# Start-up semaphore waits across the Pool, Act, DVE and PE streams, with the first trips of the mixer and gather/scatter loops taken out of their loops

A Trainium2 kernel in raw Bass, reviewed for correctness before it was run.

## The reference

~~~python
import jax
import jax.numpy as jnp
from jax import lax
import numpy as np
D_MODEL = 1024
BATCH = 1
SEQ = 1024
DEPTH = 1
GRID_W = 64
CTX_LEN = 256
N_MIXERS = 2
N_LAYERS_A = (DEPTH + N_MIXERS - 1) // N_MIXERS
N_LAYERS_B = DEPTH // N_MIXERS
N_MOD = 6
EPS = 1e-6
DIRECTIONS = (False, True)
D_RNN = 1280
RG_BLOCKS = 10
RG_BLOCK = D_RNN // RG_BLOCKS
RG_C = 8.0
CONV_W = 4
CONV_LEFT = 2
HG_HEADS = 8
HG_DK = 128
HG_WIDTH = HG_HEADS * HG_DK
HG_CHUNK = 64
HG_GROUPS = 5
N_EXPERTS = 16
CAPACITY_FACTOR = 2
EXPERT_FF = 2048
kernel_name = 'hybrid_rglru_hgrn2_ecmoe_dit'
def rms_norm(x, g):
    xf = x.astype(jnp.float32)
    y = xf * lax.rsqrt(jnp.mean(xf * xf, axis=-1, keepdims=True) + EPS)
    return (y * g.astype(jnp.float32)).astype(x.dtype)
def modulate(x, shift, scale):
    return x * (1.0 + scale) + shift
def centred_dwconv(u, w, b):
    length = u.shape[-2]
    pad = [(0, 0)] * (u.ndim - 2) + [(CONV_LEFT, CONV_W - 1 - CONV_LEFT), (0, 0)]
    up = jnp.pad(u, pad)
    return b + sum(w[j] * up[..., j:j + length, :] for j in range(CONV_W))
def _scan_combine(left, right):
    a_l, h_l = left
    a_r, h_r = right
    return a_l * a_r, a_r * h_l + h_r
def diag_scan(a, b, h0, reverse):
    first = -1 if reverse else 0
    b = b.at[:, first].add(a[:, first] * h0)
    _, h = lax.associative_scan(_scan_combine, (a, b), reverse=reverse, axis=1)
    return h
def diag_final_state(log_a, b, reverse):
    if reverse:
        log_a, b = jnp.flip(log_a, 1), jnp.flip(b, 1)
    cum = jnp.cumsum(log_a, axis=1)
    return jnp.sum(jnp.exp(cum[:, -1:] - cum) * b, axis=1)
def rglru_coeffs(u, w_a, b_a, w_x, b_x, lam):
    bsz, length, _ = u.shape
    ub = u.reshape(bsz, length, RG_BLOCKS, RG_BLOCK)
    r = jax.nn.sigmoid(jnp.einsum('blnc,ncd->blnd', ub, w_a).reshape(bsz, length, D_RNN) + b_a)
    i = jax.nn.sigmoid(jnp.einsum('blnc,ncd->blnd', ub, w_x).reshape(bsz, length, D_RNN) + b_x)
    log_a = -RG_C * r * jax.nn.softplus(-lam)
    b = jnp.sqrt(-jnp.expm1(2.0 * log_a)) * (i * u)
    return log_a, b
def rglru_mixer(h_ctx, h_lat, rows, w_in, conv_w, conv_b, w_a, b_a, w_x, b_x, lam, w_out, need_ctx_out):
    f32 = jnp.float32
    bsz, seq, _ = h_lat.shape
    z_lat = (h_lat @ w_in).astype(f32)
    g_lat = z_lat[..., :D_RNN]
    u_lat = centred_dwconv(z_lat[..., D_RNN:].reshape(bsz, rows, GRID_W, D_RNN), conv_w, conv_b)
    u_lat = u_lat.reshape(bsz, seq, D_RNN)
    u_ctx = centred_dwconv((h_ctx @ w_in[:, D_RNN:]).astype(f32), conv_w, conv_b)
    h0 = jnp.zeros((bsz, D_RNN), f32)
    y_lat = 0.0
    y_ctx = 0.0
    for d, reverse in enumerate(DIRECTIONS):
        la_c, b_c = rglru_coeffs(u_ctx, w_a[d], b_a[d], w_x[d], b_x[d], lam[d])
        if need_ctx_out:
            hc = diag_scan(jnp.exp(la_c), b_c, h0, reverse)
            y_ctx = y_ctx + hc
            h_end = hc[:, 0] if reverse else hc[:, -1]
        else:
            h_end = diag_final_state(la_c, b_c, reverse)
        la_l, b_l = rglru_coeffs(u_lat, w_a[d], b_a[d], w_x[d], b_x[d], lam[d])
        y_lat = y_lat + diag_scan(jnp.exp(la_l), b_l, h_end, reverse)
    out_lat = (jax.nn.gelu(g_lat) * y_lat).astype(h_lat.dtype) @ w_out
    if not need_ctx_out:
        return None, out_lat
    g_ctx = (h_ctx @ w_in[:, :D_RNN]).astype(f32)
    out_ctx = (jax.nn.gelu(g_ctx) * y_ctx).astype(h_ctx.dtype) @ w_out
    return out_ctx, out_lat
def hgrn2_chunkwise(q, k, v, log_f, s0):
    bsz, length, nh, dk = q.shape
    n = length // HG_CHUNK
    rs = lambda t: t.reshape(bsz, n, HG_CHUNK, nh, t.shape[-1])
    q, k, v, log_f = rs(q), rs(k), rs(v), rs(log_f)
    cum = jnp.cumsum(log_f, axis=2)
    tot = cum[:, :, -1]
    q_in = q * jnp.exp(cum)
    k_in = k * jnp.exp(-cum)
    k_end = k * jnp.exp(tot[:, :, None] - cum)
    tril = jnp.tril(jnp.ones((HG_CHUNK, HG_CHUNK), bool))
    att = jnp.where(tril, jnp.einsum('bnthk,bnshk->bnhts', q_in, k_in), 0.0)
    o = jnp.einsum('bnhts,bnshv->bnthv', att, v)
    ds = jnp.einsum('bnshk,bnshv->bnhkv', k_end, v)
    def step(s, xs):
        dec, d_s = xs
        return dec[..., None] * s + d_s, s
    s_end, s_prev = lax.scan(step, s0, (jnp.moveaxis(jnp.exp(tot), 1, 0), jnp.moveaxis(ds, 1, 0)))
    o = o + jnp.einsum('bnthk,bnhkv->bnthv', q_in, jnp.moveaxis(s_prev, 0, 1))
    return o.reshape(bsz, length, nh, v.shape[-1]), s_end
def hgrn2_dir(q, k, v, log_f, s0, reverse):
    if reverse:
        q, k, v, log_f = jnp.flip(q, 1), jnp.flip(k, 1), jnp.flip(v, 1), jnp.flip(log_f, 1)
    o, s_end = hgrn2_chunkwise(q, k, v, log_f, s0)
    return (jnp.flip(o, 1) if reverse else o), s_end
def hgrn2_final_state(k, v, log_f, reverse):
    if reverse:
        k, v, log_f = jnp.flip(k, 1), jnp.flip(v, 1), jnp.flip(log_f, 1)
    cum = jnp.cumsum(log_f, axis=1)
    return jnp.einsum('blhk,blhv->bhkv', k * jnp.exp(cum[:, -1:] - cum), v)
def hgrn2_mixer(h_ctx, h_lat, w_in, lb, norm_g, w_out, need_ctx_out):
    f32 = jnp.float32
    W = HG_WIDTH
    heads = lambda t: t.reshape(t.shape[0], t.shape[1], HG_HEADS, HG_DK)
    grp = lambda z, off, g: z[..., g * W - off:(g + 1) * W - off]
    def forget(zf, lb_d):
        f = lb_d + (1.0 - lb_d) * jax.nn.sigmoid(zf)
        return heads(jnp.log(f)), heads((1.0 - lb_d) * jax.nn.sigmoid(-zf))
    def readout(o, g, dtype):
        of = o * lax.rsqrt(jnp.mean(o * o, axis=-1, keepdims=True) + EPS) * norm_g.reshape(HG_HEADS, HG_DK)
        of = of.reshape(o.shape[0], o.shape[1], W) * jax.nn.silu(g)
        return of.astype(dtype) @ w_out
    z = (h_lat @ w_in).astype(f32)
    q_l, i_l = heads(jax.nn.silu(grp(z, 0, 0))), heads(grp(z, 0, 1))
    off = 0 if need_ctx_out else W
    zc = (h_ctx @ w_in[:, off:(HG_GROUPS * W if need_ctx_out else 4 * W)]).astype(f32)
    i_c = heads(grp(zc, off, 1))
    bsz = h_lat.shape[0]
    s0 = jnp.zeros((bsz, HG_HEADS, HG_DK, HG_DK), f32)
    if need_ctx_out:
        q_c = heads(jax.nn.silu(grp(zc, off, 0)))
    o_lat = 0.0
    o_ctx = 0.0
    for d, reverse in enumerate(DIRECTIONS):
        lf_c, k_c = forget(grp(zc, off, 2 + d), lb[d])
        if need_ctx_out:
            o_c, s_end = hgrn2_dir(q_c, k_c, i_c, lf_c, s0, reverse)
            o_ctx = o_ctx + o_c
        else:
            s_end = hgrn2_final_state(k_c, i_c, lf_c, reverse)
        lf_l, k_l = forget(grp(z, 0, 2 + d), lb[d])
        o_l, _ = hgrn2_dir(q_l, k_l, i_l, lf_l, s_end, reverse)
        o_lat = o_lat + o_l
    out_lat = readout(o_lat, grp(z, 0, 4), h_lat.dtype)
    if not need_ctx_out:
        return None, out_lat
    return readout(o_ctx, grp(zc, off, 4), h_ctx.dtype), out_lat
def expert_choice_ffn(h, w_router, w_gate, w_up, w_down):
    bsz, n, dm = h.shape
    cap = CAPACITY_FACTOR * n // N_EXPERTS
    aff = jax.nn.softmax((h @ w_router).astype(jnp.float32), axis=-1)
    gate, idx = lax.top_k(jnp.swapaxes(aff, 1, 2), cap)
    xg = jax.vmap(lambda hb, ib: hb[ib])(h, idx)
    hid = jax.nn.silu(jnp.einsum('becd,edf->becf', xg, w_gate)) * jnp.einsum('becd,edf->becf', xg, w_up)
    y = jnp.einsum('becf,efd->becd', hid, w_down) * gate[..., None].astype(h.dtype)
    return jax.vmap(lambda yb, ib: jnp.zeros((n, dm), yb.dtype).at[ib.reshape(-1)].add(yb.reshape(-1, dm)))(y, idx)
def setup_inputs(seed: int = 0) -> dict:
    key = jax.random.key(seed)
    ks = iter(jax.random.split(key, 32))
    nrm = lambda shape, scale: scale * jax.random.normal(next(ks), shape, jnp.float32)
    D = D_MODEL
    a_pow = jax.random.uniform(next(ks), (N_LAYERS_A, 2, D_RNN), jnp.float32, 0.9, 0.999)
    a_base = a_pow ** (1.0 / RG_C)
    a_lambda = jnp.log(a_base) - jnp.log1p(-a_base)
    return {
        'x': nrm((BATCH, SEQ, D), 1.0),
        'c': nrm((BATCH, D), 1.0),
        'ctx': nrm((BATCH, CTX_LEN, D), 1.0),
        'c_ctx': nrm((D,), 1.0),
        'ada_w': nrm((DEPTH, D, N_MOD * D), 0.5 * D ** -0.5),
        'ada_b': nrm((DEPTH, N_MOD * D), 0.01),
        'norm_mix_g': 1.0 + nrm((DEPTH, D), 0.02),
        'norm_ffn_g': 1.0 + nrm((DEPTH, D), 0.02),
        'final_g': 1.0 + nrm((D,), 0.02),
        'a_w_in': nrm((N_LAYERS_A, D, 2 * D_RNN), D ** -0.5),
        'a_conv_w': nrm((N_LAYERS_A, CONV_W, D_RNN), CONV_W ** -0.5),
        'a_conv_b': nrm((N_LAYERS_A, D_RNN), 0.01),
        'a_gate_wa': nrm((N_LAYERS_A, 2, RG_BLOCKS, RG_BLOCK, RG_BLOCK), RG_BLOCK ** -0.5),
        'a_gate_ba': nrm((N_LAYERS_A, 2, D_RNN), 0.01),
        'a_gate_wx': nrm((N_LAYERS_A, 2, RG_BLOCKS, RG_BLOCK, RG_BLOCK), RG_BLOCK ** -0.5),
        'a_gate_bx': nrm((N_LAYERS_A, 2, D_RNN), 0.01),
        'a_lambda': a_lambda,
        'a_w_out': nrm((N_LAYERS_A, D_RNN, D), D_RNN ** -0.5),
        'b_w_in': nrm((N_LAYERS_B, D, HG_GROUPS * HG_WIDTH), D ** -0.5),
        'b_lb_logits': nrm((2, DEPTH, HG_WIDTH), 0.1),
        'b_norm_g': 1.0 + nrm((N_LAYERS_B, HG_WIDTH), 0.02),
        'b_w_out': nrm((N_LAYERS_B, HG_WIDTH, D), HG_WIDTH ** -0.5),
        'router_w': nrm((DEPTH, D, N_EXPERTS), D ** -0.5),
        'exp_w_gate': nrm((DEPTH, N_EXPERTS, D, EXPERT_FF), D ** -0.5),
        'exp_w_up': nrm((DEPTH, N_EXPERTS, D, EXPERT_FF), D ** -0.5),
        'exp_w_down': nrm((DEPTH, N_EXPERTS, EXPERT_FF, D), EXPERT_FF ** -0.5),
    }
def reference(x, c, ctx, c_ctx, ada_w, ada_b, norm_mix_g, norm_ffn_g, final_g,
              a_w_in, a_conv_w, a_conv_b, a_gate_wa, a_gate_ba, a_gate_wx, a_gate_bx, a_lambda, a_w_out,
              b_w_in, b_lb_logits, b_norm_g, b_w_out,
              router_w, exp_w_gate, exp_w_up, exp_w_down):
    rows = x.shape[1] // GRID_W
    p = jax.nn.softmax(b_lb_logits.astype(jnp.float32), axis=1)
    lower_bounds = jnp.cumsum(p, axis=1) - p
    silu_c = jax.nn.silu(c)
    silu_cc = jax.nn.silu(c_ctx)
    for l in range(DEPTH):
        last = l == DEPTH - 1
        j = l // N_MIXERS
        mod = (silu_c @ ada_w[l] + ada_b[l]).reshape(x.shape[0], N_MOD, 1, D_MODEL)
        n_cm = 2 if last else N_MOD
        mod_c = (silu_cc @ ada_w[l, :, :n_cm * D_MODEL] + ada_b[l, :n_cm * D_MODEL]).reshape(n_cm, D_MODEL)
        h_lat = modulate(rms_norm(x, norm_mix_g[l]), mod[:, 0], mod[:, 1])
        h_ctx = modulate(rms_norm(ctx, norm_mix_g[l]), mod_c[0], mod_c[1])
        if l % N_MIXERS == 0:
            y_ctx, y_lat = rglru_mixer(h_ctx, h_lat, rows, a_w_in[j], a_conv_w[j], a_conv_b[j],
                                       a_gate_wa[j], a_gate_ba[j], a_gate_wx[j], a_gate_bx[j],
                                       a_lambda[j], a_w_out[j], not last)
        else:
            y_ctx, y_lat = hgrn2_mixer(h_ctx, h_lat, b_w_in[j], lower_bounds[:, l], b_norm_g[j],
                                       b_w_out[j], not last)
        x = x + mod[:, 2] * y_lat
        h = modulate(rms_norm(x, norm_ffn_g[l]), mod[:, 3], mod[:, 4])
        x = x + mod[:, 5] * expert_choice_ffn(h, router_w[l], exp_w_gate[l], exp_w_up[l], exp_w_down[l])
        if not last:
            ctx = ctx + mod_c[2] * y_ctx
            hc = modulate(rms_norm(ctx, norm_ffn_g[l]), mod_c[3], mod_c[4])
            ctx = ctx + mod_c[5] * expert_choice_ffn(hc, router_w[l], exp_w_gate[l], exp_w_up[l], exp_w_down[l])
    return rms_norm(x, final_g)
_drawn_inputs = setup_inputs
def setup_inputs(seed=0):
    import zlib
    import numpy as np
    out = dict(_drawn_inputs(seed))
    spreads = {}
    factors = {'norm_mix_g': 4.244,
     'norm_ffn_g': 8.0,
     'final_g': 2.927,
     'a_conv_b': 2.885,
     'a_gate_ba': 8.0,
     'a_gate_bx': 8.0}
    for name, (base, spread) in spreads.items():
        noise = np.random.default_rng([zlib.crc32(name.encode()), seed]).standard_normal(out[name].shape)
        drawn = base * np.exp(spread * noise) if base else spread * noise
        out[name] = jnp.asarray(drawn.astype(out[name].dtype))
    for name, factor in factors.items():
        out[name] = (out[name] * factor).astype(out[name].dtype)
    return out
~~~

## The kernel before

This version passed the check below.

Parts that the change does not touch are left out, as marked.

~~~python
import concourse.bass as bass
from concourse import mybir
F32 = mybir.dt.float32
F32R = mybir.dt.float32r
I32 = mybir.dt.int32
U32 = mybir.dt.uint32
ALU = mybir.AluOpType
ACT = mybir.ActivationFunctionType
AX = mybir.AxisListType
KB = 1024
def build(nc, x, c, ctx, c_ctx, ada_w, ada_b, norm_mix_g, norm_ffn_g, final_g, a_w_in, a_conv_w,
          a_conv_b, a_gate_wa, a_gate_ba, a_gate_wx, a_gate_bx, a_lambda, a_w_out, router_w,
          exp_w_gate, exp_w_up, exp_w_down, out):
    P = 128
    SEQ, D = x.shape[1:]
    CTX = ctx.shape[1]
    KD = D // P
    NT = SEQ // P
    NCT = CTX // P
    LEN = SEQ + CTX
    D_RNN = a_w_out.shape[1]
    NB = D_RNN // P
    GRID_W = 64
    ROWS = SEQ // GRID_W
    TAPS, CENTRE = 4, 2
    E = router_w.shape[2]
    CAP = 2 * SEQ // E
    FF = exp_w_gate.shape[3]
    HALF = 512
    NF = FF // HALF
    EPS = 1e-6
    RG_C = 8.0
    assert CAP == P and KD * LEN == NB * D and NF == 4
    SEGS = [(0, HALF), (HALF, HALF), (SEQ, CTX)]
# ... lines 35 to 68 left out
    SM = 203
# ... lines 70 to 102 left out
    NS = 6
# ... lines 104 to 120 left out
    psum = nc.alloc_psum_tensor("psum", [P, 8, HALF], F32)
    pu = psum[:, 0:3, :].rearrange("p b f -> p (b f)")
    bank = lambda b: psum[:, b, :]
    y_scr = nc.dram_tensor("y_scr", [2, NB, P, SEQ], F32).ap()
    x_scr = nc.dram_tensor("x_scr", [SEQ, D], F32).ap()
    n_scr = nc.dram_tensor("n_scr", [SEQ, D], F32).ap()
    mod_scr = nc.dram_tensor("mod_scr", [4 * D], F32).ap()
# ... lines 128 to 135 left out
    names = """small_loaded ident_ready ada_loaded_a ada_loaded_b vec_turned vec_ready
        silu_ready mod_rows_done mod_rows_ready mod_turned mod_col_ready softplus_step squares_done rms_done
        rstd_ready xn_ready x_turned hf_ready hT_h_ready hT_l_ready
        win_loaded win_h_ready win_l_ready u_done g_done gate_done conv_init conv_done u_h_ready
        u_l_ready gelu_done sig_done a_done t_done v_done q_done w_done s_done b_done scan_ctx
        scan_done y_sum y_done y_h_ready y_l_ready y_stored ada_chunk_loaded ada_done
        ada_out mod_stored wo_loaded wo_h_ready wo_l_ready late_loaded rows3_turned mod2_step
        yt_loaded_a yt_loaded_b xt_loaded_a xt_loaded_b proj_done gated_done x2_ready sq2_done
        rms2_done rstd2_ready xn2_ready xn_turned h2T_ready logits_done
        soft_step exp_done aff_turned aff_row_ready top_step top_turned chosen_ready
        id_ready first_id_ready gathered xg_turned xgT_ready xgT_h_ready xgT_l_ready part_h_ready part_l_ready
        chunk_used silu_done hid_ready hid_turned hidT_h_ready hidT_l_ready
        y_ready id2_ready scattered fin_g_loaded fin_sq fin_rms fin_rstd
        fin_ready fin_stored""".split()
    s = {n: nc.semaphore(n).__enter__() for n in names}
    raw_loaded = [nc.semaphore(f"raw_loaded{i}").__enter__() for i in range(NS)]
    x_loaded = [nc.semaphore(f"x_loaded{t}").__enter__() for t in range(NT + NCT)]
    fin_loaded = [nc.semaphore(f"fin_loaded{t}").__enter__() for t in range(NT)]
    x2_stored = [nc.semaphore(f"x2_stored{i}").__enter__() for i in range(2)]
    n_stored = [nc.semaphore(f"n_stored{i}").__enter__() for i in range(2)]
    PER_SLOT = 16 * NT // 2
    class S:
        pass
    S = S()
    S.__dict__.update(s)
    V_ADA, V_NM, V_NF, V_CB, V_BA, V_BX, V_LAM, V_C = 0, 16, 24, 32, 42, 62, 82, 102
    V_END = V_C + 2 * KD
# ... lines 163 to 185 left out
            order += [("d", f - 1, 0), ("d", f - 1, 1)]
    CH = len(order)
    assert CH % NS == 0
    at = {key: i for i, key in enumerate(order)}
    used = lambda e, key: e * CH + at[key] - 1
    gate_at = lambda e, f: used(e, ("g", f, 1))
    up_at = lambda e, f: used(e, ("u", f, 1))
    down_at = lambda e, f: used(e + 1 if f == NF - 1 else e, ("d", f, 1))
    two_before = lambda e, f: (e, f - 2) if f >= 2 else (e - 1, f - 2 + NF)
    with nc.Block() as block:
        @block.sync
        def _(sp):
            for dst, row, src, n in small:
                sp.dma_start(dst[row:row + n, :], src).then_inc(S.small_loaded, 16)
            def load_ada1(i):
                if i >= 2:
                    sp.wait_ge(S.mod_rows_done, i - 1)
                sp.dma_start(ada1[i % 2][:], ada_v[:, :, i * HALF:(i + 1) * HALF]).then_inc(ada_sem[i % 2], 16)
            def load_x(t):
# ... lines 205 to 226 left out
            load_ada2(0)
            def block_loads(n, ada=True):
                sp.wait_ge(S.win_h_ready, n)
                sp.wait_ge(S.win_l_ready, n)
                load_block(n)
                if ada:
                    load_ada2(n)
            with sp.Fori(1, N_ADA2) as n:
                block_loads(n)
            for n in range(N_ADA2, NB):
                block_loads(n, ada=False)
            for i in range(NB // 2):
# ... lines 239 to 244 left out
                sp.dma_start(win_raw[:].rearrange("p k f -> p (k f)").rearrange("p (n d) -> p n d", n=2),
                             wo_v[:, 2 * i:2 * i + 2, :]).then_inc(S.wo_loaded, 16)
            sp.wait_ge(S.mod_stored, 16 * N_ADA2)
            sp.wait_ge(S.y_l_ready, NB)
            sp.wait_ge(S.y_h_ready, NB)
            row_of = lambda ap: ap.rearrange("(o f) -> o f", o=1).broadcast_to((P, D))
# ... lines 251 to 253 left out
            sp.dma_start(router[:], router_w[0].rearrange("(k p) e -> p k e", p=P)).then_inc(S.late_loaded, 16)
            sp.wait_ge(S.y_stored, 32 * NB)
            def tile_loads(t, slot, j):
                if j is not None:
                    sp.wait_ge(S.proj_done, (t - 1) * 2)
                    sp.wait_ge(S.x2_ready, t - 1)
                cols = bass.ds(t * P, P)
                sem = [S.yt_loaded_a, S.yt_loaded_b][slot]
                sp.dma_start(yt_h[slot][:].bitcast(F32), y_scr[0].rearrange("n c t -> c n t")[:, :, cols]).then_inc(sem, 16)
                sp.dma_start(yt_l[slot][:].bitcast(F32), y_scr[1].rearrange("n c t -> c n t")[:, :, cols]).then_inc(sem, 16)
                sp.dma_start(xt[slot][:], x[0, cols, :]).then_inc([S.xt_loaded_a, S.xt_loaded_b][slot], 16)
            def tile_stores(t, slot):
# ... lines 266 to 271 left out
            tile_loads(1, 1, None)
            with sp.Fori(0, NT // 2 - 1) as j:
                for slot in range(2):
                    tile_stores(j * 2 + slot, slot)
                    tile_loads(j * 2 + slot + 2, slot, j)
            def load_chunk(e, i, first=False):
# ... lines 278 to 283 left out
                else:
                    src = (wg_v if kind == "g" else wu_v)[bass.ds(e, 1), :, 4 * half:4 * half + 4, f * HALF:(f + 1) * HALF]
                    dst = raw[slot][:].rearrange("p (k f) -> p k f", k=4)
                if not first:
                    sp.wait_ge(S.part_h_ready, e * CH + i - NS - 1)
                    sp.wait_ge(S.part_l_ready, e * CH + i - NS - 1)
                sp.dma_start(dst, src.rearrange("o p k f -> (o p) k f")).then_inc(raw_loaded[slot], 16)
            sp.wait_ge(S.wo_h_ready, NB // 2)
            sp.wait_ge(S.wo_l_ready, NB // 2)
            sp.wait_ge(S.gate_done, 12 * NB)
            for i in range(2, 2 + NS):
                load_chunk(0, i, first=True)
            for t in range(NT - 2, NT):
                tile_stores(t, t % 2)
            for i in range(2 + NS, CH):
                load_chunk(0, i)
            with sp.Fori(1, E) as e:
                for i in range(CH):
                    load_chunk(e, i)
# ... lines 303 to 305 left out
            sp.dma_start(fin_g[:], row_of(final_g)).then_inc(S.fin_g_loaded, 16)
            sp.wait_ge(S.scattered, 16 * E)
            for t in range(NT):
                sp.dma_start(fin_in[:, t, :], x_scr[t * P:(t + 1) * P, :]).then_inc(fin_loaded[t], 16)
# ... lines 310 to 317 left out
        def _(pool):
            nc.gpsimd.memset(ident[:], 0.0).then_inc(S.ident_ready, 1)
            nc.gpsimd.memset(eps[:], EPS)
            pool.wait_ge(S.ident_ready, 1)
            nc.gpsimd.affine_select(out=ident[:], in_=ident[:], compare_op=ALU.not_equal, fill=1.0, base=0,
                                    pattern=[[-1, P]], channel_multiplier=1).then_inc(S.ident_ready, 1)
            def mixer_block(n):
                for d in range(2):
                    pool.wait_ge(S.sig_done, n * 12 + 6 * d + 6)
                    nc.gpsimd.tensor_tensor(i_d[d][:], i_d[d][:], u[:], ALU.mult).then_inc(S.v_done, 1)
                for d in range(2):
                    pool.wait_ge(S.t_done, n * 2 + d + 1)
                    nc.gpsimd.tensor_tensor(r_d[d][:], a_d[d][:], a_d[d][:], ALU.mult).then_inc(S.q_done, 1)
                for part, (buf, ready) in enumerate(((y_h, S.y_h_ready), (y_l, S.y_l_ready))):
                    pool.wait_ge(ready, n + 1)
                    pool.dma_start(y_scr[part, bass.ds(n, 1)].rearrange("o c t -> (o c) t"), buf[:].bitcast(F32)).then_inc(S.y_stored, 16)
            def store_mod(n):
                pool.wait_ge(S.ada_out, n + 1)
                pool.dma_start(mod_scr[bass.ds(n * HALF, HALF)].rearrange("(o f) -> o f", o=1),
                               mod_out[:, 0, :]).then_inc(S.mod_stored, 16)
            with pool.Fori(0, N_ADA2) as n:
                store_mod(n)
                mixer_block(n)
            for n in range(N_ADA2, NB):
                mixer_block(n)
            def gather(e, id_sem, count):
                nc.gpsimd.tensor_copy(id_gather[:], tok_id[:, bass.ds(e, 1)]).then_inc(id_sem, 1)
                pool.wait_ge(S.ident_ready, 2)
                pool.wait_ge(id_sem, count)
                nc.gpsimd.indirect_dma_start(xg[:], None, n_scr, bass.IndirectOffsetOnAxis(ap=id_gather[:, 0:1], axis=0)
                                             ).then_inc(S.gathered, 16)
            def scatter(e, count):
                pool.wait_ge(S.scattered, e * 16)
                pool.wait_ge(S.y_ready, count * 2)
                nc.gpsimd.tensor_copy(id_scatter[:], tok_id[:, bass.ds(e, 1)]).then_inc(S.id2_ready, 1)
                pool.wait_ge(S.ident_ready, 2)
                pool.wait_ge(S.id2_ready, count)
                nc.gpsimd.indirect_dma_start(x_scr, bass.IndirectOffsetOnAxis(ap=id_scatter[:, 0:1], axis=0), y_out[:],
                                             None, compute_op=ALU.add).then_inc(S.scattered, 16)
            pool.wait_ge(S.chosen_ready, 2)
            for i in range(2):
                pool.wait_ge(x2_stored[i], PER_SLOT)
                pool.wait_ge(n_stored[i], PER_SLOT)
            gather(0, S.first_id_ready, 1)
            with pool.Fori(0, E - 1) as e:
                pool.wait_ge(S.gathered, (e + 1) * 16)
                pool.wait_ge(S.xgT_h_ready, e + 1)
                gather(e + 1, S.id_ready, e + 1)
                scatter(e, e + 1)
            scatter(E - 1, E)
            pool.wait_ge(S.scattered, 16 * E)
            pool.wait_ge(S.y_stored, 32 * NB)
            pool.wait_ge(S.mod_stored, 16 * N_ADA2)
        @block.scalar
        def _(act):
# ... lines 373 to 384 left out
                    act.wait_ge(S.ident_ready, 2)
                    nc.scalar.activation(stat[:, 1, lo:t + 1], stat[:, 0, lo:t + 1], ACT.Sqrt, scale=1.0 / D,
                                         bias=eps[:]).then_inc(S.rms_done, 1)
            for n, (g, k) in enumerate(groups):
                lo, w = SEGS[g]
                act.wait_ge(S.hf_ready, n + 1)
                copy(hT_h[:, k, lo:lo + w], hf[:, n % 2, 0:w]).then_inc(S.hT_h_ready, 1)
            def split_win(n, slot):
                act.wait_ge(S.win_loaded, n * 64 + 64)
                act.wait_ge(S.gate_done, (n - 1) * 12)
                copy(win_h[slot][:], win_raw[:])
                copy(gatew_h[slot][:], gate_raw[:]).then_inc(S.win_h_ready, 1)
            act.wait_ge(S.win_loaded, 64)
            copy(win_h[0][:], win_raw[:])
            copy(gatew_h[0][:], gate_raw[:]).then_inc(S.win_h_ready, 1)
            def mixer_block(n, slot, last=False):
                act.wait_ge(S.v_done, n * 2)
                act.wait_ge(S.u_l_ready, n)
                act.wait_ge(S.u_done, n + 1)
                nc.scalar.activation(u[:], pu[:, 0:LEN], ACT.Identity, scale=block_col[slot][:, 5 + CENTRE:6 + CENTRE],
                                     bias=block_col[slot][:, 0:1]).then_inc(S.conv_init, 1)
                act.wait_ge(S.conv_done, (n + 1) * 6)
                act.wait_ge(S.scan_done, n * 2)
                copy(u_h[:], u[:]).then_inc(S.u_h_ready, 1)
                if not last:
                    split_win(n + 1, 1 - slot)
                act.wait_ge(S.g_done, n + 1)
                act.wait_ge(S.y_l_ready, n)
                nc.scalar.activation(y[:], psum[:, 3:5, :].rearrange("p b f -> p (b f)"),
                                     ACT.Gelu_apprx_tanh).then_inc(S.gelu_done, 1)
                act.wait_ge(S.y_stored, n * 32)
                act.wait_ge(S.y_sum, n)
                for m in range(4):
                    d, is_i = divmod(m, 2)
                    col = block_col[slot][:, 1 + 2 * is_i + d:2 + 2 * is_i + d]
                    for g, (lo, w) in enumerate(SEGS):
                        act.wait_ge(S.gate_done, n * 12 + 3 * m + g + 1)
                        nc.scalar.activation((i_d if is_i else r_d)[d][:, lo:lo + w], bank(5 + g)[:, 0:w], ACT.Sigmoid,
                                             bias=col).then_inc(S.sig_done, 1)
                for d in range(2):
                    act.wait_ge(S.sig_done, n * 12 + 6 * d + 3)
                    nc.scalar.activation(a_d[d][:], r_d[d][:], ACT.Exp, scale=block_col[slot][:, 9 + d:10 + d]).then_inc(S.a_done, 1)
                    nc.scalar.activation(t_d[d][:], r_d[d][:], ACT.Tanh, scale=block_col[slot][:, 11 + d:12 + d]).then_inc(S.t_done, 1)
                for d in range(2):
                    act.wait_ge(S.w_done, n * 2 + d + 1)
                    nc.scalar.activation(t_d[d][:], t_d[d][:], ACT.Sqrt).then_inc(S.s_done, 1)
                act.wait_ge(S.y_done, n + 1)
                copy(y_h[:], y[:]).then_inc(S.y_h_ready, 1)
            with act.Fori(0, NB // 2 - 1) as j:
                mixer_block(j * 2, 0)
                mixer_block(j * 2 + 1, 1)
            mixer_block(NB - 2, 0)
            mixer_block(NB - 1, 1, last=True)
            act.wait_ge(S.g_done, NB)
            for i in range(NB // 2):
                act.wait_ge(S.wo_loaded, 16 * (i + 1))
                copy(act_h[:, 2 * i * D:(2 * i + 2) * D], win_raw[:].rearrange("p k f -> p (k f)")).then_inc(S.wo_h_ready, 1)
            def norm2(t, slot, j):
                act.wait_ge(S.x2_ready, t + 1)
                if j is not None:
                    act.wait_ge(n_stored[slot], j * 16)
                    act.wait_ge(S.xn_turned, t - 1)
                nc.scalar.activation(xn[slot][:], x2[slot][:], ACT.Square, accum_out=stat[:, 0, slot:slot + 1]).then_inc(S.sq2_done, 1)
                act.wait_ge(S.sq2_done, t + 1)
                nc.scalar.activation(stat[:, 1, slot:slot + 1], stat[:, 0, slot:slot + 1], ACT.Sqrt, scale=1.0 / D,
                                     bias=eps[:]).then_inc(S.rms2_done, 1)
            def modulate2(t):
                act.wait_ge(S.xn_turned, t + 1)
                act.wait_ge(S.logits_done, t)
                for k in range(KD):
                    last = nc.scalar.activation(h2T[:, k, :], bank(4 + k // 4)[:, (k % 4) * P:(k % 4 + 1) * P], ACT.Identity,
                                                scale=scale2[:, k:k + 1], bias=shift2[:, k:k + 1])
                last.then_inc(S.h2T_ready, 1)
            act.wait_ge(S.mod2_step, 2)
            norm2(0, 0, None)
            norm2(1, 1, None)
            modulate2(0)
            with act.Fori(1, NT // 2) as j:
                for slot in range(2):
                    t = j * 2 + slot
# ... lines 465 to 469 left out
            def split(e, key):
# ... lines 471 to 473 left out
                act.wait_ge(raw_loaded[slot], e * (CH // NS * 16) + (i // NS) * 16 + uses)
                if not (isinstance(e, int) and e == 0 and i < 2 + NS):
                    act.wait_ge(S.chunk_used, e * CH + i - NS - 1)
                copy(part_h[slot][:], raw[slot][:]).then_inc(S.part_h_ready, 1)
            def hidden(e, f):
                act.wait_ge(S.chunk_used, gate_at(e, f))
                if not (isinstance(e, int) and e == 0 and f < 2):
                    act.wait_ge(S.hid_ready, e * NF + f - 1)
                nc.scalar.activation(act_g[f % 2][:], bank(2 * (f % 2)), ACT.Silu).then_inc(S.silu_done, 1)
            def turn_hidden(e, f):
                act.wait_ge(S.hid_turned, e * NF + f + 1)
                if not (isinstance(e, int) and e == 0 and f < 2):
                    act.wait_ge(S.chunk_used, down_at(*two_before(e, f)))
                copy(hidT_h[f % 2][:], bank(4 + f % 2)).then_inc(S.hidT_h_ready, 1)
            def expert(e, first=False):
                if not first:
                    split(e, ("d", 3, 0))
                    split(e, ("d", 3, 1))
                    turn_hidden(e - 1, 3)
                for k in range(KD):
                    if k % 4 == 0:
                        act.wait_ge(S.xg_turned, e * 2 + k // 4 + 1)
                    if k == 0:
                        act.wait_ge(S.xgT_l_ready, e)
                    last = nc.scalar.activation(xgT[:, k, :], bank(k // 4)[:, (k % 4) * P:(k % 4 + 1) * P],
                                                ACT.Identity, scale=scale2[:, k:k + 1], bias=shift2[:, k:k + 1])
                    if k % 4 == 3:
                        last.then_inc(S.xgT_ready, 1)
                act.wait_ge(S.xgT_ready, e * 2 + 2)
                if not first:
                    act.wait_ge(S.chunk_used, up_at(e - 1, NF - 1))
                copy(xgT_h[:], xgT[:]).then_inc(S.xgT_h_ready, 1)
                for f in range(NF):
                    for key in (("g", f, 0), ("g", f, 1), ("u", f, 0), ("u", f, 1)):
# ... lines 508 to 511 left out
                    if f:
                        split(e, ("d", f - 1, 0))
                        split(e, ("d", f - 1, 1))
            expert(0, first=True)
            with act.Fori(1, E) as e:
                expert(e)
            split(E, ("d", 3, 0))
# ... lines 519 to 528 left out
        def _(dve):
# ... lines 530 to 613 left out
            def mixer_block(n, slot, ada, last=False):
# ... lines 615 to 617 left out
                for i, j in enumerate([0, 1, 3]):
# ... lines 619 to 621 left out
                    if i:
                        dve.wait_ge(S.conv_done, n * 6 + 2 * i)
                    v.scalar_tensor_tensor(lat[:, :, a:GRID_W - b], z_lat[:, :, b:GRID_W - a], col, lat[:, :, a:GRID_W - b],
                                           ALU.mult, ALU.add).then_inc(S.conv_done, 1)
                    v.scalar_tensor_tensor(con[:, a:CTX - b], z_con[:, b:CTX - a], col, con[:, a:CTX - b],
                                           ALU.mult, ALU.add).then_inc(S.conv_done, 1)
                dve.wait_ge(S.u_h_ready, n + 1)
                v.tensor_tensor(u_l[:], u[:], u_h[:].bitcast(F32), ALU.subtract).then_inc(S.u_l_ready, 1)
                if not last:
                    split_win(n + 1, 1 - slot)
                if ada:
                    dve.wait_ge(S.ada_done, n + 1)
                    dve.wait_ge(S.mod_stored, n * 16)
                    v.tensor_tensor(mod_out[:, 0, :], bank(7)[0:1, :], mod_bias[:, 0, :], ALU.add).then_inc(S.ada_out, 1)
                for d in range(2):
                    dve.wait_ge(S.q_done, n * 2 + d + 1)
                    v.scalar_tensor_tensor(t_d[d][:], r_d[d][:], 1.0, t_d[d][:], ALU.add, ALU.mult).then_inc(S.w_done, 1)
                for d in range(2):
                    dve.wait_ge(S.s_done, n * 2 + d + 1)
                    v.tensor_tensor(t_d[d][:], t_d[d][:], i_d[d][:], ALU.mult).then_inc(S.b_done, 1)
                    dve.wait_ge(S.b_done, n * 2 + d + 1)
                    h = r_d[d]
# ... lines 644 to 648 left out
                    v.tensor_tensor_scan(flip(h[:, 0:SEQ]), flip(a_d[d][:, 0:SEQ]), flip(t_d[d][:, 0:SEQ]), end,
                                         ALU.mult, ALU.add).then_inc(S.scan_done, 1)
                dve.wait_ge(S.scan_done, n * 2 + 2)
                v.tensor_tensor(r_d[0][:, 0:SEQ], r_d[0][:, 0:SEQ], r_d[1][:, 0:SEQ], ALU.add).then_inc(S.y_sum, 1)
                dve.wait_ge(S.y_sum, n + 1)
                dve.wait_ge(S.gelu_done, n + 1)
                v.tensor_tensor(y[:], y[:], r_d[0][:, 0:SEQ], ALU.mult).then_inc(S.y_done, 1)
                dve.wait_ge(S.y_h_ready, n + 1)
                v.tensor_tensor(y_l[:], y[:], y_h[:].bitcast(F32), ALU.subtract).then_inc(S.y_l_ready, 1)
            with dve.Fori(0, NB // 2 - 1) as j:
                mixer_block(j * 2, 0, True)
                mixer_block(j * 2 + 1, 1, True)
            mixer_block(NB - 2, 0, False)
            mixer_block(NB - 1, 1, False, last=True)
            for i in range(NB // 2):
                dve.wait_ge(S.wo_h_ready, i + 1)
                cols = slice(2 * i * D, (2 * i + 2) * D)
                v.tensor_tensor(act_l[:, cols], win_raw[:].rearrange("p k f -> p (k f)"), act_h[:, cols].bitcast(F32),
                                ALU.subtract).then_inc(S.wo_l_ready, 1)
# ... lines 668 to 670 left out
            def residual(t, slot, j):
                for half in range(2):
                    dve.wait_ge(S.proj_done, t * 2 + half + 1)
                    if j is not None:
                        dve.wait_ge(x2_stored[slot], j * 16)
                    cols = slice(half * HALF, (half + 1) * HALF)
# ... lines 677 to 685 left out
            for t in range(2):
                dve.wait_ge([S.xt_loaded_a, S.xt_loaded_b][t], 16)
                residual(t, t, None)
                scale_rows(t, t)
            with dve.Fori(1, NT // 2) as j:
                for slot in range(2):
                    t = j * 2 + slot
# ... lines 693 to 698 left out
            wide = lambda i: col(i).rearrange("p (t o) -> p t o", o=1).broadcast_to((P, NT, E))
            dve.wait_ge(S.logits_done, NT)
            v.tensor_reduce(col(0), logits, AX.X, ALU.max).then_inc(S.soft_step, 1)
            dve.wait_ge(S.soft_step, 1)
# ... lines 703 to 732 left out
            def gate_up(e, f):
                dve.wait_ge(S.silu_done, e * NF + f + 1)
                dve.wait_ge(S.chunk_used, up_at(e, f))
                if not (isinstance(e, int) and e == 0 and f < 2):
                    dve.wait_ge(S.hid_turned, e * NF + f - 1)
                v.tensor_tensor(hid[f % 2][:], act_g[f % 2][:], bank(2 * (f % 2) + 1), ALU.mult).then_inc(S.hid_ready, 1)
            def turn_hidden(e, f):
                dve.wait_ge(S.hidT_h_ready, e * NF + f + 1)
                v.tensor_tensor(hidT_l[f % 2][:], bank(4 + f % 2).rearrange("p (k t) -> p k t", t=P), hidT_h[f % 2][:].bitcast(F32),
                                ALU.subtract).then_inc(S.hidT_l_ready, 1)
            def expert_out(e):
                dve.wait_ge(S.chunk_used, down_at(e, NF - 1))
                dve.wait_ge(S.scattered, e * 16)
                for half in range(2):
                    cols = slice(half * HALF, (half + 1) * HALF)
                    v.scalar_tensor_tensor(y_out[:, cols], bank(6 + half), gate_v[:, bass.ds(e, 1)], gate5_row[:, cols],
                                           ALU.mult, ALU.mult).then_inc(S.y_ready, 1)
            def expert(e, first=False):
                if not first:
                    split(e, ("d", 3, 0))
                    split(e, ("d", 3, 1))
                    turn_hidden(e - 1, 3)
                dve.wait_ge(S.xgT_h_ready, e + 1)
                v.tensor_tensor(xgT_l[:], xgT[:], xgT_h[:].bitcast(F32), ALU.subtract).then_inc(S.xgT_l_ready, 1)
                for f in range(NF):
                    for key in (("g", f, 0), ("g", f, 1), ("u", f, 0), ("u", f, 1)):
                        split(e, key)
                    if f:
                        turn_hidden(e, f - 1)
                        split(e, ("d", f - 1, 0))
                        split(e, ("d", f - 1, 1))
                    elif not first:
                        expert_out(e - 1)
                    gate_up(e, f)
            expert(0, first=True)
            with dve.Fori(1, E) as e:
                expert(e)
            split(E, ("d", 3, 0))
# ... lines 771 to 781 left out
        def _(pe):
# ... lines 783 to 821 left out
                last.then_inc(S.x_turned, 1)
            pe.wait_ge(S.hf_ready, len(groups))
            pe.wait_ge(S.mod_col_ready, 1)
            pe.wait_ge(S.hT_l_ready, len(groups))
            def mixer_block(n, slot, ada):
                wh, wl, gh, gl = win_h[slot], win_l[slot], gatew_h[slot], gatew_l[slot]
                project = lambda out_ap, c0, lo, w: three(out_ap, [
                    ((wh[:, k, c0:c0 + P], wl[:, k, c0:c0 + P]), (hT_h[:, k, lo:lo + w], hT_l[:, k, lo:lo + w])) for k in range(KD)])
                pe.wait_ge(S.win_l_ready, n + 1)
                pe.wait_ge(S.conv_done, n * 6)
                for lo, w in SEGS:
                    last = project(pu[:, lo:lo + w], P, lo, w)
                last.then_inc(S.u_done, 1)
                if ada:
                    pe.wait_ge(S.ada_chunk_loaded, n * 32 + 32)
                    pe.wait_ge(S.sig_done, n * 12)
                    for k in range(KD):
                        last = mm(bank(7)[0:1, :], silu_c[:, 0, k:k + 1], ada_buf[:, k, :], start=(k == 0), stop=(k == KD - 1))
                    last.then_inc(S.ada_done, 1)
                pe.wait_ge(S.gelu_done, n)
                for half in range(2):
                    last = project(bank(3 + half), 0, half * HALF, HALF)
                last.then_inc(S.g_done, 1)
                pe.wait_ge(S.u_l_ready, n + 1)
                if ada:
                    pe.wait_ge(S.ada_out, n + 1)
                for m in range(4):
                    d, is_i = divmod(m, 2)
                    q = 2 * is_i + d
                    for g, (lo, w) in enumerate(SEGS):
                        if m == 0:
                            pe.wait_ge(S.sig_done, n * 12)
                        else:
                            pe.wait_ge(S.sig_done, n * 12 + 3 * (m - 1) + g + 1)
                        three(bank(5 + g)[:, 0:w], [((gh[:, q, :], gl[:, q, :]), (u_h[:, lo:lo + w], u_l[:, lo:lo + w]))]
                              ).then_inc(S.gate_done, 1)
            with pe.Fori(0, NB // 2 - 1) as j:
                mixer_block(j * 2, 0, True)
                mixer_block(j * 2 + 1, 1, True)
            mixer_block(NB - 2, 0, False)
            mixer_block(NB - 1, 1, False)
            pe.wait_ge(S.late_loaded, 64)
            pe.wait_ge(S.sig_done, 12 * NB)
            nc.tensor.transpose(bank(7)[:, 0:2 * KD], rows3[:], ident[0:2 * KD, 0:2 * KD]).then_inc(S.rows3_turned, 1)
            def project_out(t, slot, uses, first):
                pe.wait_ge([S.yt_loaded_a, S.yt_loaded_b][slot], uses)
                for half in range(2):
                    if not first:
                        pe.wait_ge(S.gated_done, (t - 1) * 2)
                    cols = slice(half * HALF, (half + 1) * HALF)
                    three(bank(2 * slot + half), [((yt_h[slot][:, n, :], yt_l[slot][:, n, :]), (wo_h[:, n, cols], wo_l[:, n, cols]))
                                                  for n in range(NB)]).then_inc(S.proj_done, 1)
            def turn_tile(t, slot):
                pe.wait_ge(S.xn2_ready, t + 1)
                pe.wait_ge(S.h2T_ready, t)
                for k in range(KD):
                    last = nc.tensor.transpose(bank(4 + k // 4)[:, (k % 4) * P:(k % 4 + 1) * P], xn[slot][:, k * P:(k + 1) * P], ident[:])
                last.then_inc(S.xn_turned, 1)
            def route(t):
                pe.wait_ge(S.h2T_ready, t + 1)
                for k in range(KD):
                    last = mm(bank(6)[:, bass.ds(t * E, E)], h2T[:, k, :], router[:, k, :], start=(k == 0), stop=(k == KD - 1))
                last.then_inc(S.logits_done, 1)
            pe.wait_ge(S.wo_l_ready, NB // 2)
            pe.wait_ge(S.y_done, NB)
            project_out(0, 0, 32, True)
            project_out(1, 1, 32, True)
            turn_tile(0, 0)
            with pe.Fori(1, NT // 2) as j:
                for slot in range(2):
                    t = j * 2 + slot
# ... lines 893 to 909 left out
            def in_product(e, kind, f):
                dst = bank(2 * (f % 2) + (kind == "u"))
                if not (isinstance(e, int) and e == 0 and f < 2):
                    pe.wait_ge(S.hid_ready, e * NF + f - 1)
                for half in range(2):
# ... lines 915 to 924 left out
                last.then_inc(S.chunk_used, 1)
            def turn_hidden(e, f):
                pe.wait_ge(S.hid_ready, e * NF + f + 1)
                for k in range(4):
                    last = nc.tensor.transpose(bank(4 + f % 2)[:, k * P:(k + 1) * P], hid[f % 2][:, k * P:(k + 1) * P], ident[:])
                last.then_inc(S.hid_turned, 1)
            def down_product(e, f, e_at):
                pe.wait_ge(S.hidT_l_ready, e * NF + f + 1)
                if f == 0:
                    pe.wait_ge(S.y_ready, e * 2)
                for half in range(2):
                    key = ("d", f, half)
                    wh, wl = weights("d", at[key] % NS)
                    pe.wait_ge(S.part_l_ready, used(e_at, key))
                    for k in range(2):
                        kk = 2 * half + k
                        for n in range(2):
                            cols = slice(n * HALF, (n + 1) * HALF)
                            first, final = f == 0 and kk == 0, f == NF - 1 and kk == 3
                            mm(bank(6 + n), hidT_h[f % 2][:, kk, :], wh[:, k, cols], start=first, stop=False)
                            mm(bank(6 + n), hidT_l[f % 2][:, kk, :], wh[:, k, cols], start=False, stop=False)
# ... lines 946 to 949 left out
            def turn_rows(e, first):
                pe.wait_ge(S.gathered, e * 16 + 16)
                for half in range(2):
                    if not first and half == 0:
                        pe.wait_ge(S.hid_ready, e * NF - 1)
                    for k in range(4):
# ... lines 956 to 958 left out
            def expert(e, first=False):
                if not first:
                    turn_hidden(e - 1, 3)
                turn_rows(e, first)
                if not first:
                    down_product(e - 1, 3, e)
                pe.wait_ge(S.xgT_l_ready, e + 1)
                for f in range(NF):
                    in_product(e, "g", f)
# ... lines 968 to 970 left out
                    if f:
                        down_product(e, f - 1, e)
            expert(0, first=True)
            with pe.Fori(1, E) as e:
                expert(e)
            turn_hidden(E - 1, 3)
            down_product(E - 1, 3, E)
_INS = ['x', 'c', 'ctx', 'c_ctx', 'ada_w', 'ada_b', 'norm_mix_g', 'norm_ffn_g', 'final_g', 'a_w_in', 'a_conv_w',
        'a_conv_b', 'a_gate_wa', 'a_gate_ba', 'a_gate_wx', 'a_gate_bx', 'a_lambda', 'a_w_out', 'router_w',
        'exp_w_gate', 'exp_w_up', 'exp_w_down']
def kernel(**inputs):
    import numpy as _np
    import concourse.bacc as _bacc
    from concourse import mybir as _mybir
    from concourse.bass_utils import run_bass_kernel_spmd as _run
    nc = _bacc.Bacc("TRN2", target_bir_lowering=False, num_devices=1)
    arrays, args = {}, {}
    for name in _INS:
        a = _np.ascontiguousarray(inputs[name])
        arrays[f"in_{name}_dram"] = a
        args[name] = nc.dram_tensor(f"in_{name}_dram", a.shape, _mybir.dt.from_np(a.dtype), kind="ExternalInput").ap()
    out = nc.dram_tensor("out_0_dram", inputs["x"].shape, _mybir.dt.float32, kind="ExternalOutput").ap()
# ... lines 993 to 996 left out
~~~

## The change

On the first pass through a buffer there is no earlier user to wait for, yet the code still issues waits for a count of zero. The new helper `wait_past` emits a wait only when its value is symbolic or a positive integer. The first two mixer blocks on Act, DVE and PE, and the first trip of the gather and scatter loop on Pool, become straight-line code with integer indices, so these empty waits disappear at build time. The remaining trips stay in loops that start at 1 and keep every wait.

~~~diff
--- before.py
+++ after.py
@@ -191,8 +191,11 @@
     gate_at = lambda e, f: used(e, ("g", f, 1))
     up_at = lambda e, f: used(e, ("u", f, 1))
     down_at = lambda e, f: used(e + 1 if f == NF - 1 else e, ("d", f, 1))
     two_before = lambda e, f: (e, f - 2) if f >= 2 else (e - 1, f - 2 + NF)
+    def wait_past(eng, sem, value):
+        if not (isinstance(value, int) and value <= 0):
+            eng.wait_ge(sem, value)
     with nc.Block() as block:
         @block.sync
         def _(sp):
             for dst, row, src, n in small:
@@ -346,9 +349,9 @@
                 pool.wait_ge(id_sem, count)
                 nc.gpsimd.indirect_dma_start(xg[:], None, n_scr, bass.IndirectOffsetOnAxis(ap=id_gather[:, 0:1], axis=0)
                                              ).then_inc(S.gathered, 16)
             def scatter(e, count):
-                pool.wait_ge(S.scattered, e * 16)
+                wait_past(pool, S.scattered, e * 16)
                 pool.wait_ge(S.y_ready, count * 2)
                 nc.gpsimd.tensor_copy(id_scatter[:], tok_id[:, bass.ds(e, 1)]).then_inc(S.id2_ready, 1)
                 pool.wait_ge(S.ident_ready, 2)
                 pool.wait_ge(S.id2_ready, count)
@@ -358,9 +361,13 @@
             for i in range(2):
                 pool.wait_ge(x2_stored[i], PER_SLOT)
                 pool.wait_ge(n_stored[i], PER_SLOT)
             gather(0, S.first_id_ready, 1)
-            with pool.Fori(0, E - 1) as e:
+            pool.wait_ge(S.gathered, 16)
+            pool.wait_ge(S.xgT_h_ready, 1)
+            gather(1, S.id_ready, 1)
+            scatter(0, 1)
+            with pool.Fori(1, E - 1) as e:
                 pool.wait_ge(S.gathered, (e + 1) * 16)
                 pool.wait_ge(S.xgT_h_ready, e + 1)
                 gather(e + 1, S.id_ready, e + 1)
                 scatter(e, e + 1)
@@ -390,31 +397,31 @@
                 act.wait_ge(S.hf_ready, n + 1)
                 copy(hT_h[:, k, lo:lo + w], hf[:, n % 2, 0:w]).then_inc(S.hT_h_ready, 1)
             def split_win(n, slot):
                 act.wait_ge(S.win_loaded, n * 64 + 64)
-                act.wait_ge(S.gate_done, (n - 1) * 12)
+                wait_past(act, S.gate_done, (n - 1) * 12)
                 copy(win_h[slot][:], win_raw[:])
                 copy(gatew_h[slot][:], gate_raw[:]).then_inc(S.win_h_ready, 1)
             act.wait_ge(S.win_loaded, 64)
             copy(win_h[0][:], win_raw[:])
             copy(gatew_h[0][:], gate_raw[:]).then_inc(S.win_h_ready, 1)
             def mixer_block(n, slot, last=False):
-                act.wait_ge(S.v_done, n * 2)
-                act.wait_ge(S.u_l_ready, n)
+                wait_past(act, S.v_done, n * 2)
+                wait_past(act, S.u_l_ready, n)
                 act.wait_ge(S.u_done, n + 1)
                 nc.scalar.activation(u[:], pu[:, 0:LEN], ACT.Identity, scale=block_col[slot][:, 5 + CENTRE:6 + CENTRE],
                                      bias=block_col[slot][:, 0:1]).then_inc(S.conv_init, 1)
                 act.wait_ge(S.conv_done, (n + 1) * 6)
-                act.wait_ge(S.scan_done, n * 2)
+                wait_past(act, S.scan_done, n * 2)
                 copy(u_h[:], u[:]).then_inc(S.u_h_ready, 1)
                 if not last:
                     split_win(n + 1, 1 - slot)
                 act.wait_ge(S.g_done, n + 1)
-                act.wait_ge(S.y_l_ready, n)
+                wait_past(act, S.y_l_ready, n)
                 nc.scalar.activation(y[:], psum[:, 3:5, :].rearrange("p b f -> p (b f)"),
                                      ACT.Gelu_apprx_tanh).then_inc(S.gelu_done, 1)
-                act.wait_ge(S.y_stored, n * 32)
-                act.wait_ge(S.y_sum, n)
+                wait_past(act, S.y_stored, n * 32)
+                wait_past(act, S.y_sum, n)
                 for m in range(4):
                     d, is_i = divmod(m, 2)
                     col = block_col[slot][:, 1 + 2 * is_i + d:2 + 2 * is_i + d]
                     for g, (lo, w) in enumerate(SEGS):
@@ -429,9 +436,11 @@
                     act.wait_ge(S.w_done, n * 2 + d + 1)
                     nc.scalar.activation(t_d[d][:], t_d[d][:], ACT.Sqrt).then_inc(S.s_done, 1)
                 act.wait_ge(S.y_done, n + 1)
                 copy(y_h[:], y[:]).then_inc(S.y_h_ready, 1)
-            with act.Fori(0, NB // 2 - 1) as j:
+            mixer_block(0, 0)
+            mixer_block(1, 1)
+            with act.Fori(1, NB // 2 - 1) as j:
                 mixer_block(j * 2, 0)
                 mixer_block(j * 2 + 1, 1)
             mixer_block(NB - 2, 0)
             mixer_block(NB - 1, 1, last=True)
@@ -449,9 +458,9 @@
                 nc.scalar.activation(stat[:, 1, slot:slot + 1], stat[:, 0, slot:slot + 1], ACT.Sqrt, scale=1.0 / D,
                                      bias=eps[:]).then_inc(S.rms2_done, 1)
             def modulate2(t):
                 act.wait_ge(S.xn_turned, t + 1)
-                act.wait_ge(S.logits_done, t)
+                wait_past(act, S.logits_done, t)
                 for k in range(KD):
                     last = nc.scalar.activation(h2T[:, k, :], bank(4 + k // 4)[:, (k % 4) * P:(k % 4 + 1) * P], ACT.Identity,
                                                 scale=scale2[:, k:k + 1], bias=shift2[:, k:k + 1])
                 last.then_inc(S.h2T_ready, 1)
@@ -493,9 +502,9 @@
                 for k in range(KD):
                     if k % 4 == 0:
                         act.wait_ge(S.xg_turned, e * 2 + k // 4 + 1)
                     if k == 0:
-                        act.wait_ge(S.xgT_l_ready, e)
+                        wait_past(act, S.xgT_l_ready, e)
                     last = nc.scalar.activation(xgT[:, k, :], bank(k // 4)[:, (k % 4) * P:(k % 4 + 1) * P],
                                                 ACT.Identity, scale=scale2[:, k:k + 1], bias=shift2[:, k:k + 1])
                     if k % 4 == 3:
                         last.then_inc(S.xgT_ready, 1)
@@ -630,9 +639,9 @@
                 if not last:
                     split_win(n + 1, 1 - slot)
                 if ada:
                     dve.wait_ge(S.ada_done, n + 1)
-                    dve.wait_ge(S.mod_stored, n * 16)
+                    wait_past(dve, S.mod_stored, n * 16)
                     v.tensor_tensor(mod_out[:, 0, :], bank(7)[0:1, :], mod_bias[:, 0, :], ALU.add).then_inc(S.ada_out, 1)
                 for d in range(2):
                     dve.wait_ge(S.q_done, n * 2 + d + 1)
                     v.scalar_tensor_tensor(t_d[d][:], r_d[d][:], 1.0, t_d[d][:], ALU.add, ALU.mult).then_inc(S.w_done, 1)
@@ -654,9 +663,11 @@
                 dve.wait_ge(S.gelu_done, n + 1)
                 v.tensor_tensor(y[:], y[:], r_d[0][:, 0:SEQ], ALU.mult).then_inc(S.y_done, 1)
                 dve.wait_ge(S.y_h_ready, n + 1)
                 v.tensor_tensor(y_l[:], y[:], y_h[:].bitcast(F32), ALU.subtract).then_inc(S.y_l_ready, 1)
-            with dve.Fori(0, NB // 2 - 1) as j:
+            mixer_block(0, 0, True)
+            mixer_block(1, 1, True)
+            with dve.Fori(1, NB // 2 - 1) as j:
                 mixer_block(j * 2, 0, True)
                 mixer_block(j * 2 + 1, 1, True)
             mixer_block(NB - 2, 0, False)
             mixer_block(NB - 1, 1, False, last=True)
@@ -741,9 +752,9 @@
                 v.tensor_tensor(hidT_l[f % 2][:], bank(4 + f % 2).rearrange("p (k t) -> p k t", t=P), hidT_h[f % 2][:].bitcast(F32),
                                 ALU.subtract).then_inc(S.hidT_l_ready, 1)
             def expert_out(e):
                 dve.wait_ge(S.chunk_used, down_at(e, NF - 1))
-                dve.wait_ge(S.scattered, e * 16)
+                wait_past(dve, S.scattered, e * 16)
                 for half in range(2):
                     cols = slice(half * HALF, (half + 1) * HALF)
                     v.scalar_tensor_tensor(y_out[:, cols], bank(6 + half), gate_v[:, bass.ds(e, 1)], gate5_row[:, cols],
                                            ALU.mult, ALU.mult).then_inc(S.y_ready, 1)
@@ -827,19 +838,19 @@
                 wh, wl, gh, gl = win_h[slot], win_l[slot], gatew_h[slot], gatew_l[slot]
                 project = lambda out_ap, c0, lo, w: three(out_ap, [
                     ((wh[:, k, c0:c0 + P], wl[:, k, c0:c0 + P]), (hT_h[:, k, lo:lo + w], hT_l[:, k, lo:lo + w])) for k in range(KD)])
                 pe.wait_ge(S.win_l_ready, n + 1)
-                pe.wait_ge(S.conv_done, n * 6)
+                wait_past(pe, S.conv_done, n * 6)
                 for lo, w in SEGS:
                     last = project(pu[:, lo:lo + w], P, lo, w)
                 last.then_inc(S.u_done, 1)
                 if ada:
                     pe.wait_ge(S.ada_chunk_loaded, n * 32 + 32)
-                    pe.wait_ge(S.sig_done, n * 12)
+                    wait_past(pe, S.sig_done, n * 12)
                     for k in range(KD):
                         last = mm(bank(7)[0:1, :], silu_c[:, 0, k:k + 1], ada_buf[:, k, :], start=(k == 0), stop=(k == KD - 1))
                     last.then_inc(S.ada_done, 1)
-                pe.wait_ge(S.gelu_done, n)
+                wait_past(pe, S.gelu_done, n)
                 for half in range(2):
                     last = project(bank(3 + half), 0, half * HALF, HALF)
                 last.then_inc(S.g_done, 1)
                 pe.wait_ge(S.u_l_ready, n + 1)
@@ -849,14 +860,16 @@
                     d, is_i = divmod(m, 2)
                     q = 2 * is_i + d
                     for g, (lo, w) in enumerate(SEGS):
                         if m == 0:
-                            pe.wait_ge(S.sig_done, n * 12)
+                            wait_past(pe, S.sig_done, n * 12)
                         else:
                             pe.wait_ge(S.sig_done, n * 12 + 3 * (m - 1) + g + 1)
                         three(bank(5 + g)[:, 0:w], [((gh[:, q, :], gl[:, q, :]), (u_h[:, lo:lo + w], u_l[:, lo:lo + w]))]
                               ).then_inc(S.gate_done, 1)
-            with pe.Fori(0, NB // 2 - 1) as j:
+            mixer_block(0, 0, True)
+            mixer_block(1, 1, True)
+            with pe.Fori(1, NB // 2 - 1) as j:
                 mixer_block(j * 2, 0, True)
                 mixer_block(j * 2 + 1, 1, True)
             mixer_block(NB - 2, 0, False)
             mixer_block(NB - 1, 1, False)
@@ -872,9 +885,9 @@
                     three(bank(2 * slot + half), [((yt_h[slot][:, n, :], yt_l[slot][:, n, :]), (wo_h[:, n, cols], wo_l[:, n, cols]))
                                                   for n in range(NB)]).then_inc(S.proj_done, 1)
             def turn_tile(t, slot):
                 pe.wait_ge(S.xn2_ready, t + 1)
-                pe.wait_ge(S.h2T_ready, t)
+                wait_past(pe, S.h2T_ready, t)
                 for k in range(KD):
                     last = nc.tensor.transpose(bank(4 + k // 4)[:, (k % 4) * P:(k % 4 + 1) * P], xn[slot][:, k * P:(k + 1) * P], ident[:])
                 last.then_inc(S.xn_turned, 1)
             def route(t):
@@ -930,9 +943,9 @@
                 last.then_inc(S.hid_turned, 1)
             def down_product(e, f, e_at):
                 pe.wait_ge(S.hidT_l_ready, e * NF + f + 1)
                 if f == 0:
-                    pe.wait_ge(S.y_ready, e * 2)
+                    wait_past(pe, S.y_ready, e * 2)
                 for half in range(2):
                     key = ("d", f, half)
                     wh, wl = weights("d", at[key] % NS)
                     pe.wait_ge(S.part_l_ready, used(e_at, key))
~~~

## The check

The check is the build for the chip, then a run in the instruction-level simulator with its race detector on. The run must end, and the outputs must be finite and agree with the reference within bounds. The ways it can end:

A. it passes
B. a data race: two accesses to the same memory (SBUF, PSUM or DRAM) that nothing orders, a PSUM bank conflict among them
C. a semaphore race: a wait that different increments can meet, or an increment or clear that is not ordered with a wait and can change what the wait sees
D. deadlock or hang: instructions wait on each other for ever, whether the build finds the cycle, the simulator stops, or the run times out
E. NaN or inf turns up in an output or on the way
F. wrong values: finite, but they differ from the reference by more than the check allows
G. a read of memory that was never written or still holds another tile's data, or an access out of bounds
H. the build refuses the kernel: no space, an operand or instruction that the hardware rules do not allow, or a check of the builder such as low-precision accumulation
I. the chip stops the program with an error

## The review, before the run

The risk lies in three places: a wait dropped that was doing work, a trip lost or doubled by the peeling, and code that now sees an integer where it used to see a loop variable.

**The helper.** `if not (isinstance(value, int) and value <= 0): eng.wait_ge(sem, value)` short-circuits for a symbolic value, so waits in loops are all kept. An integer wait is dropped only at 0 or below, which any semaphore count already satisfies. `(e-1)*16` in `expert_out(e - 1)` is symbolic and still emits its harmless zero wait at e=1.

**Mixer trips.** NB is 10, so `Fori(0, 4)` ran blocks 0 to 7. Now blocks 0 and 1 are peeled, `Fori(1, 4)` runs 2 to 7, and 8 and 9 follow as before. Act, DVE and PE change identically. Slots stay `mixer_block(0, 0)` and `mixer_block(1, 1)`. N_ADA2 is 4·1024/512 = 8, and the peeled DVE and PE blocks pass `ada=True`, so `ada_done` and `ada_out` still reach 8. Pool's mixer loop and SP's loads are untouched and match these counts.

**Dropped at n=0.** On Act these are `v_done`, `u_l_ready`, `scan_done`, `y_l_ready`, `y_stored` and `y_sum`. On PE they are `conv_done`, `sig_done` and `gelu_done`, and on DVE `mod_stored`. Each guards reuse by block n-1, which does not exist. Earlier users of the PSUM banks are covered by the waits ahead of the loop: `hf_ready`, `mod_col_ready` and `hT_l_ready`.

**Dropped at n=1 in `split_win`.** `(n - 1) * 12` is 0 for block 1, whose slot 1 weights are written for the first time. For block 2 in slot 0 the value is 12, emitted symbolically from the j=0-equivalent peeled block 1 as integer 12. It therefore still protects `gatew_h[0]` from the block 0 gate matmuls.

**Waits at n=1.** These are now integer immediates, all positive: `v_done` 2, `scan_done` 2, `y_stored` 32, `sig_done` 12 and `conv_done` 6. `y_stored` 32 needs both 16-count stores of block 0. Block 1's stores need `y_h_ready` 2, which comes later on Act, so no other increment can satisfy that wait.

**Pool gather and scatter.** The peeled trip waits `gathered` 16 and `xgT_h_ready` 1, then does `gather(1, S.id_ready, 1)` and `scatter(0, 1)`. `Fori(1, 15)` covers e=1 to 14, and `scatter(E - 1, E)` ends it. `id_ready` expects e+1, so 2 at e=1, which matches. `id_gather` and `xg` are reused only after `gathered` and `xgT_h_ready`. Scatter e=1 waits `scattered` 16, so accumulating DMAs into `x_scr` remain serial, and `id_scatter` stays protected. The total is 16 scatters, matching SP's `16 * E`.

**Other drops.** `logits_done` 0, `h2T_ready` 0, `xgT_l_ready` 0 and `y_ready` 0 occur at the first tile or expert, where banks 4–7 and `xgT` have no previous user in that phase. Bank 4–7 handovers between phases rest on waits that are unchanged.

**Integer indices.** `mixer_block(NB - 2, ...)`, `gather(0, ...)` and `scatter(E - 1, E)` already took plain integers, so `bass.ds` and the wait arithmetic accept them. The `ada=True` branch with an integer uses fixed slices only.

**Deadlock.** The per-engine instruction order is the same as before and no wait was added or raised, so no new cycle can arise.

**Numerics, shapes and memory.** No operand, tile, dtype or matmul flag changes. Only the instruction streams grow.

The place that deserves the least trust is the DVE mixer body and its `split_win`, because parts of both are not shown and the body now runs with n=0 and 1 as integers, `split_win` with 1 and 2. The mixer body already ran with integers 8 and 9, without its `ada` branch, and `split_win` with 0 and 9, and integer zero waits were accepted in the version before.

Chances: A 94%, B 1.5%, C 1%, D 1%, E 0.3%, F 0.5%, G 0.5%, H 1%, I 0.2%.

Forecast: A.

## The result

The version passed the check.

## Which parts matter

Each of these was run through the same check:

- the change without its part at lines 394 to 407 (from `act.wait_ge(S.gate_done, (n - 1) * 12)`) of the kernel before: passed the check
- the change without its part at lines 412 to 497 (from `act.wait_ge(S.y_l_ready, n)`) of the kernel before: passed the check

## Why

The change removes only waits that held nothing back, and it moves trips out of loops without changing their order or number. The run passed, so the question is what kept each risky place sound.

**The helper drops nothing useful.** `wait_past` skips a wait only when `isinstance(value, int) and value <= 0`. These counts start at zero and only `then_inc` moves them in the printed code, so such a wait is met at once. Loop values are not integers and keep their waits. The kernel before already issued integer zero waits, for example `act.wait_ge(S.logits_done, t)` from `modulate2(0)`, and it passed.

**The runs with a part left out agree.** One run dropped lines 394 to 407, so `split_win(1, 1)` again issued a wait on `gate_done` for 0. It passed. The other dropped lines 412 to 497, which include Act's peeled blocks. Act then ran `Fori(0, NB // 2 - 1)` while DVE and PE kept their peeled form, and that passed too. On Act, the peeled and looped forms both pass this check, and so does the form with some of the empty waits kept. The Pool, DVE and PE parts were not tested alone.

**Mixer trips.** NB is 1280 / 128 = 10. The old loop ran j = 0 to 3, which is blocks 0 to 7. The new code runs blocks 0 and 1, then `Fori(1, NB // 2 - 1)` for blocks 2 to 7, then 8 and 9. Had one engine kept the start at 0, blocks 0 and 1 would have run twice there. On PE that would raise `u_done` above the block count and let Act read `pu` too early (not run).

**Waits that are integers now but still needed.** At block 1, `wait_past(pe, S.sig_done, n * 12)` asks for 12. It stands before PE's product into `bank(7)`, which Act's last sigmoid of block 0 reads. Nothing printed ties the waits before it in block 1 (`win_l_ready`, `conv_done`, `ada_chunk_loaded`) to that sigmoid, though `load_ada2` and DVE's `split_win` are left out. A helper that skipped every integer would let PE write bank 7 during the read. The Trainium skill's PSUM page says two engines on one bank and quadrant at once are an error. That slip was not run.

**`y_stored`.** At block 1 Act waits for 32, the sum of block 0's two stores. A semaphore shared by DMAs can mislead, because increments of a later transfer may fill the count (the Trainium skill's DMA page). Here block 1's stores need `y_h_ready` 2, which Act signals only after this wait, so only block 0 can fill the 32.

**Gather and scatter.** The peeled trip waits `gathered` 16 and `xgT_h_ready` 1, which frees `id_gather` and `xg`. It then runs `gather(1, S.id_ready, 1)` and `scatter(0, 1)`. The loop covers e = 1 to 14 and `scatter(E - 1, E)` is the sixteenth scatter. `id_ready` is awaited as 2 at e = 1, and `scattered` as 16. A loop still starting at 0 would scatter expert 0 a second time (not run).

**Phase starts.** For the first tile, `pe.wait_ge(S.y_done, NB)` and `pe.wait_ge(S.sig_done, 12 * NB)` cover the mixer's readers of banks 4 and 5. For the first expert, PE waits on `gathered`. Pool issues that gather only after `chosen_ready`, which the router results must precede. The exact place of that increment is in lines left out.

The evidence does not settle whether the change saves time, and the printed code does not show every bank handover before the first mixer block.

## On a chip

The pass says nothing about speed: straight-line copies of the mixer block enlarge the Act, DVE and PE streams, and the Trainium skill's "Advanced Engine Details and Errata" gives an instruction cache of 32 KB (128 KB on TensorE) and counts only two lines, with 256 instructions to a line. Whether the missing waits outweigh the extra fetching was not run. On ordering, the code shows no constraint lost, since a wait for zero constrains nothing when counts begin at zero.

## The review in hindsight

The forecast was right. The deciding step was "An integer wait is dropped only at 0 or below, which any semaphore count already satisfies", joined with the trip counts of blocks 2 to 7 and experts 1 to 14. Its check that `y_stored` 32 cannot be met by block 1's stores was also sound.

Two passages are weak. The `split_win` sentence says the wait is "emitted symbolically from the j=0-equivalent peeled block 1 as integer 12", which contradicts itself: in the peeled block 1 the value is the plain integer 12, emitted because it exceeds 0.

The line "banks 4–7 and `xgT` have no previous user in that phase" leaves the handover between phases asserted. The printed `pe.wait_ge(S.y_done, NB)`, `pe.wait_ge(S.sig_done, 12 * NB)` and the `chosen_ready` to `gathered` chain would have closed most of it.

## What to carry to other kernels

When empty waits are removed at build time, check that the filter drops only integers at or below zero, then look at the second trip, where the same wait first carries a positive count. When trips are peeled from loops on several engines, count the trips per engine and match them against the increments the other engines await. Here Act passed peeled or looped while DVE and PE stayed peeled, so the form of the loop did not have to match across engines; order and counts are what to check.
